# A change to a kernel

A Trainium2 kernel in Tile. Each change is traced through the code before it is run; then its result is given, and at the end why.

## The inputs

From the reference program:

~~~python
D_MODEL = 1024
BATCH = 1
SEQ = 256
DEPTH = 2
DEC_BATCH = 8
DEC_SEQ = 1
PAST_LEN = 1024
PAGE_SIZE = 128
N_A_LAYERS = DEPTH // 2
N_B_LAYERS = DEPTH - N_A_LAYERS
SSM_GROUP = 16
N_SSM_GROUPS = D_MODEL // SSM_GROUP
SSM_STATE = 64
DT_MIN = 1e-3
DT_MAX = 1e-1
DIL_WINDOWS = (128, 512, 2048)
DIL_RATES = (1, 4, 16)
N_DIL = 3
HEADS_PER_GROUP = 8
HEAD_DIM = 64
ATTN_WIDTH = HEADS_PER_GROUP * HEAD_DIM
D_FF = 2816
EPS = 1e-6
NEG = -1e30
kernel_name = 'yoco_s5_dilated_alibi_macaron'
~~~

The reference program's inputs, by name, type and shape:

~~~text
x_prompt: float32 [1, 256, 1024]
x_sample: float32 [8, 1, 1024]
state_ssm_re: float32 [1, 8, 64, 64]
state_ssm_im: float32 [1, 8, 64, 64]
cache_kv_w128: float32 [8, 128, 2, 8, 64]
cache_kv_w512: float32 [8, 512, 2, 8, 64]
cache_kv_w2048: float32 [8, 1024, 2, 8, 64]
norm_ffn1: float32 [2, 1024]
ffn1_w_in: float32 [2, 1024, 5632]
ffn1_w_out: float32 [2, 2816, 1024]
norm_mix: float32 [2, 1024]
norm_ffn2: float32 [2, 1024]
ffn2_w_in: float32 [2, 1024, 5632]
ffn2_w_out: float32 [2, 2816, 1024]
norm_kv: float32 [1024]
norm_final: float32 [1024]
ssm_log_dt: float32 [1, 64]
ssm_lambda_re: float32 [1, 64, 64]
ssm_lambda_im: float32 [1, 64, 64]
ssm_b_re: float32 [1, 64, 64, 16]
ssm_b_im: float32 [1, 64, 64, 16]
ssm_c_re: float32 [1, 64, 16, 64]
ssm_c_im: float32 [1, 64, 16, 64]
ssm_d: float32 [1, 64, 16]
glu_w: float32 [1, 1024, 2048]
glu_b: float32 [1, 2048]
attn_w_q: float32 [1, 1024, 1536]
attn_w_kv: float32 [1024, 3072]
attn_w_o: float32 [1, 512, 1024]
~~~

## The kernel

This version passes the check below. Parts that the changes do not touch are left out, as marked.

~~~python
import math
import numpy as np
import concourse.bass as bass
from concourse import mybir
F32 = mybir.dt.float32
F32R = mybir.dt.float32r
I32 = mybir.dt.int32
AF = mybir.ActivationFunctionType
ALU = mybir.AluOpType
AX = mybir.AxisListType
PSUM = bass.MemoryType.PSUM
P = 128
KC = 8
NPR = 256
NS = 8
N = NPR + NS
HC = 22
GP = 32
EPS = 1e-6
DIL = (1, 4, 16)
NCACHE = (128, 128, 64)
NKEY = (129, 129, 65)
THIRDS = ((0, 8), (8, 15), (15, 22))
KVQ = (("k", 0), ("q", 0), ("k", 1), ("v", 0), ("q", 1), ("k", 2), ("q", 2), ("v", 1),
       ("k", 3), ("q", 3), ("v", 2), ("v", 3))
PAIR_AT = ((0, 0, 1, 2, 4, 7), (0, 0, 1, 2, 4, 10), (0, 0, 1, 2, 4, 13), (0, 0, 1, 2, 5, 8))
NBLK = 4 * (2 * HC * KC + HC * KC) + 16 * KC + 12 * KC + 24 * KC + 8 * 4
def weight_plan():
    plan = []
    def ffn(which, layer):
        for a, b in THIRDS:
            for i in range(a, b):
                for c in (i, HC + i):
                    plan.append((which + "_w_in", layer, [(k, c) for k in range(KC)]))
            for o in range(KC):
                plan.append((which + "_w_out", layer, [(k, o) for k in range(a, b)]))
    ffn("ffn1", 0)
    for k in range(0, KC, 2):
        plan.append(("glu_w", 0, [(k + i, c) for i in range(2) for c in (0, 8, 1, 9)]))
    for o in range(2, KC):
        for c in (o, 8 + o):
            plan.append(("glu_w", 0, [(k, c) for k in range(KC)]))
    ffn("ffn2", 0)
    ffn("ffn1", 1)
    for kind, j in KVQ:
        for g in range(3):
            c = 4 * g + j if kind == "q" else 8 * g + (4 if kind == "v" else 0) + j
            plan.append(("attn_w_q" if kind == "q" else "attn_w_kv", 0, [(k, c) for k in range(KC)]))
    for o in range(0, KC, 2):
        plan.append(("attn_w_o", 0, [(k, o + i) for i in range(2) for k in range(4)]))
    ffn("ffn2", 1)
    return plan
class Program:
    def __init__(self, tc, I, O):
        self.tc, self.nc, self.I, self.O = tc, tc.nc, I, O
        self.plan = weight_plan()
        self.used = 0
        self.conv = []
        self.raws = []
        self.todo = []
        self.woff = 0
        self.uid = 0
        self.queue = []
    def name(self, s):
        self.uid += 1
        return f"{s}_{self.uid}"
    def T(self, pool, shape, tag, dt=F32, bufs=1):
        return pool.tile(list(shape), dt, tag=tag, name=self.name(tag), bufs=bufs)
    def bank(self, tag):
        return self.ps.tile([P, 512], F32, tag=tag, bufs=self.psb[tag], name=self.name(tag))
    def ts(self, out, a, s1, op0, s2=None, op1=None, eng=None):
        e = eng or self.nc.vector
        if op1 is None:
            e.tensor_scalar(out=out, in0=a, scalar1=s1, scalar2=None, op0=op0)
        else:
            e.tensor_scalar(out=out, in0=a, scalar1=s1, scalar2=s2, op0=op0, op1=op1)
    def stt(self, out, a, s, b, op0, op1):
        self.nc.vector.scalar_tensor_tensor(out=out, in0=a, scalar=s, in1=b, op0=op0, op1=op1)
    def tt(self, out, a, b, op, eng=None):
        (eng or self.nc.vector).tensor_tensor(out=out, in0=a, in1=b, op=op)
    def mul(self, out, a, b, eng=None):
        self.tt(out, a, b, ALU.mult, eng)
    def add(self, out, a, b, eng=None):
        self.tt(out, a, b, ALU.add, eng)
    def sub(self, out, a, b, eng=None):
        self.tt(out, a, b, ALU.subtract, eng)
    def later(self, n, fn):
        self.queue.append([n, fn])
    def tick(self):
        due = []
        for q in self.queue:
            q[0] -= 1
        due = [q for q in self.queue if q[0] < 0]
        self.queue = [q for q in self.queue if q[0] >= 0]
        for _, fn in due:
            fn()
    def load(self):
        n = len(self.raws)
        if n == len(self.plan):
            return
        m = len(self.plan[n][2])
        raw = self.T(self.wp, [P, 1024], "wraw", bufs=3)
        src = self.I["w"][self.woff * P * P:(self.woff + m) * P * P]
        self.nc.sync.dma_start(raw[:, :m * P], src.rearrange("(p f) -> p f", p=P))
        self.woff += m
        self.raws.append(raw)
    def high(self):
        n = len(self.conv)
        if n == len(self.plan):
            return
        m = len(self.plan[n][2]) * P
        hi = self.T(self.wp, [P, 1024], "whi", F32R, bufs=3)
        lo = self.T(self.wp, [P, 1024], "wlo", F32R, bufs=3)
        self.nc.scalar.copy(hi[:, :m], self.raws[n][:, :m])
        self.conv.append([(hi[:, i:i + P], lo[:, i:i + P]) for i in range(0, m, P)])
        self.todo.append((lo[:, :m], self.raws[n][:, :m], hi.bitcast(F32)[:, :m]))
    def low(self):
        for t in self.todo:
            self.sub(*t)
            self.load()
        self.todo = []
    def slab(self, name, layer, blocks):
        n = self.used
        assert self.plan[n] == (name, layer, blocks), (self.plan[n], name, layer, blocks)
        self.used += 1
        self.low()
        return self.conv[n]
    def mm3(self, out, blk, act, first, last):
        nc = self.nc
        wh, wl = blk
        ah, al = act
        nc.tensor.matmul(out, wh, ah, start=first, stop=False)
        nc.tensor.matmul(out, wh, al, start=False, stop=False)
        nc.tensor.matmul(out, wl, ah, start=False, stop=last)
    def block(self, name, layer, c, acts, k0=0, tag="mm"):
        w = self.slab(name, layer, [(k0 + k, c) for k in range(len(acts))])
        pt = self.bank(tag)
        for k, a in enumerate(acts):
            self.mm3(pt[:, :N], w[k], a, k == 0, k == len(acts) - 1)
        self.high()
        return pt
    def pair(self, specs, acts, tag="mm", between=None):
# ... lines 143 to 150 left out
        for pt, w in zip(pts, ws):
            self.mm3(pt[:, :N], w[n - 1], acts[n - 1], False, True)
        self.high()
        self.high()
        return pts
    def split(self, pool, tag, src, scale=None, mid=None):
        nc = self.nc
        hi = self.T(pool, [P, N], tag + "h", F32R)
        lo = self.T(pool, [P, N], tag + "l", F32R)
        if scale is None:
            nc.scalar.copy(hi, src)
            if mid is not None:
                mid()
            self.sub(lo, src, hi.bitcast(F32))
        else:
            nc.scalar.activation(hi, src, AF.Copy, scale=scale)
            self.stt(lo, src, scale, hi.bitcast(F32), ALU.mult, ALU.subtract)
        return hi, lo
    def square(self, c, eng=None):
        nc = self.nc
        if c == 0:
            self.ss = self.T(self.wk, [P, N], "ss")
            nc.scalar.activation(self.ss, self.h[0], AF.Square)
        else:
            sq = self.T(self.wk, [P, N], "sq")
            nc.scalar.activation(sq, self.h[c], AF.Square)
            self.add(self.ss, self.ss, sq, eng or (nc.vector if c == KC - 1 else nc.gpsimd))
    def rsqrt(self, r, ms, n):
        v = self.T(self.wk, [P, n], "t1", bufs=2)
        a = self.T(self.wk, [P, n], "t2", bufs=2)
        self.ts(v, ms, EPS, ALU.add)
        self.ts(a.bitcast(I32), v.bitcast(I32), 1, ALU.logical_shift_right)
        self.ts(r.bitcast(I32), a.bitcast(I32), -1, ALU.mult, 0x5F3759DF, ALU.add)
        for _ in range(3):
            self.mul(a, r, r)
            self.stt(a, a, -0.5, v, ALU.mult, ALU.mult)
            self.stt(r, a, 1.5, r, ALU.add, ALU.mult)
    def norm(self, tag="r", pool=None):
        pt = self.bank("aux")
        self.nc.tensor.matmul(pt[:, :N], self.ones, self.ss, start=True, stop=True)
        r = self.T(pool or self.wk, [P, N], tag)
        self.rsqrt(r, pt[:, :N], N)
        return r
    def hg(self, c, which, tag="hg"):
        g = self.gains[:, which, c:c + 1]
        return self.split(self.act, f"{tag}{c}", self.h[c], g)
    def ffn(self, which, layer, hg, post, norm, filler=iter(())):
# ... lines 198 to 200 left out
        for third, (a, b) in enumerate(THIRDS):
            hid = []
            for i in range(a, b):
                t1 = self.T(self.wk, [P, N], "t1", bufs=2) if r is not None else None
                if i == 0:
# ... lines 206 to 208 left out
                    self.mul(t1, pa[:, :N], r)
                    nc.scalar.activation(t1, t1, AF.Silu)
                    self.low()
                    next(filler, None)
                else:
                    pa = self.block(win, layer, i, hg)
                    self.mul(t1, pa[:, :N], r)
                    nc.scalar.activation(t1, t1, AF.Silu)
                    self.low()
                    next(filler, None)
                    pb = self.block(win, layer, HC + i, hg)
                t2 = self.T(self.wk, [P, N], "t2", bufs=2)
                self.mul(t2, pb[:, :N], r)
                self.mul(t2, t2, t1)
                hid.append(self.split(self.act, f"hid{i - a}", t2, mid=self.low if i < b - 1 else None))
                self.low()
                next(filler, None)
            for o in range(KC):
                if o == 0:
# ... lines 228 to 232 left out
                else:
                    pt = pts[1]
                self.stt(self.h[o], pt[:, :N], 0.5, self.h[o], ALU.mult, ALU.add)
                if third == 2:
                    post(o)
                self.low()
                next(filler, None)
    def build(self):
        tc, nc, I = self.tc, self.nc, self.I
        self.psb = {"mm": 4, "aux": 4}
        with (
            tc.tile_pool(name="const", bufs=1) as self.cp,
            tc.tile_pool(name="weights", bufs=1) as self.wp,
            tc.tile_pool(name="acts", bufs=1) as self.act,
            tc.tile_pool(name="work", bufs=1) as self.wk,
            tc.tile_pool(name="ps", bufs=1, space=PSUM) as self.ps,
            tc.manual_schedule(),
        ):
            self.gains = self.cp.tile([P, 8, KC], F32, name="gains")
            nc.scalar.dma_start(self.gains, I["gains"])
            hx = []
            for k in range(2):
                t = self.act.tile([P, KC // 2, N], F32, name=f"h{k}")
                nc.scalar.dma_start(t, I["x"][:, 4 * k:4 * k + 4])
                hx.append(t)
            self.h = [hx[c // 4][:, c % 4] for c in range(KC)]
            self.load()
            self.ones = self.cp.tile([P, P], F32, name="ones")
            nc.vector.memset(self.ones, 1.0 / 1024.0)
            self.ident = self.cp.tile([P, P], F32, name="ident")
            with tc.tile_pool(name="s5", bufs=1) as self.s5:
                self.s5_load()
                fill = self.s5_build()
                self.load()
                self.load()
                hg = []
                for c in range(KC):
                    if c in (1, 3, 5):
                        self.high()
                    hg.append(self.hg(c, 0))
                    self.low()
                for c in range(KC):
                    self.square(c, nc.vector)
                nc.sync.dma_start(self.ident, I["ident"])
                def post(o):
                    self.square(o)
                    if o in (2, 3):
                        self.s5_up(o - 2)
                self.ffn("ffn1", 0, hg, post, self.norm, fill)
                for _ in fill:
                    pass
                hg = self.s5_mixer()
            nxt, kvt = [], []
            with tc.tile_pool(name="kvp", bufs=1) as self.kv:
                def post(o):
                    self.square(o)
                    nxt.append(self.hg(o, 3))
                    g = self.gains[:, 4, o:o + 1]
                    kvt.append(self.split(self.kv, f"hkv{o}", self.h[o], g))
                def norm():
                    self.rkv = self.norm("rkv", self.kv)
                    return self.rkv
                self.ffn("ffn2", 0, hg, post, self.norm)
                hg, nxt2 = nxt, []
                def post(o):
                    self.square(o)
                    nxt2.append(self.hg(o, 5))
                self.attn_load()
                self.ffn("ffn1", 1, hg, post, norm)
                hg = self.attention(nxt2, kvt)
            hy = []
            def post(o):
                self.square(o)
                hy.append(self.T(self.act, [P, N], f"hg{o}h"))
                nc.scalar.activation(hy[o], self.h[o], AF.Copy, scale=self.gains[:, 7, o:o + 1])
            self.ffn("ffn2", 1, hg, post, self.norm)
            r = self.norm()
            for c in range(KC):
                self.mul(hy[c], hy[c], r, nc.gpsimd if c in (2, 5) else None)
                (nc.sync if c % 2 else nc.scalar).dma_start(self.O["y"][:, c], hy[c])
    def s5_load(self):
        nc, I, s5 = self.nc, self.I, self.s5
        self.prm = s5.tile([P, 3, GP], F32, name="prm")
        nc.sync.dma_start(self.prm, I["ssm"])
        self.G = [s5.tile([P, GP, 4, 32], F32, name=f"G{j}") for j in range(2)]
        self.Tm = s5.tile([P, GP, 4, 32], F32, name="Tm")
        for t in self.G:
            nc.vector.memset(t, 0.0)
        self.glub = s5.tile([P, 16], F32, name="glub")
        nc.sync.dma_start(self.glub, I["glub"])
        self.s0 = s5.tile([P, 2, GP, NS], F32, name="s0")
        nc.sync.dma_start(self.s0, I["s0"])
        self.fins = s5.tile([P, 2, GP, NS], F32, name="fins")
        self.inj = [s5.tile([P, GP, P], F32, name=f"inj{j}") for j in range(2)]
        self.rot = [s5.tile([P, GP, 64], F32, name=f"rot{j}") for j in range(2)]
        self.fin = s5.tile([P, 2, GP], F32, name="fin")
        self.ap = [s5.tile([P, GP, 5], F32, name=f"ap{j}") for j in range(2)]
        self.mag4 = s5.tile([P, GP], F32, name="mag4")
        self.ur = [None] * KC
    def fma(self, out, a, s, b, op0, op1, eng):
        self.ts(out, a, s, op0, eng=eng)
        self.tt(out, out, b, op1, eng)
    def exp(self, out, x, tmp, e):
        a, b, c = tmp[:3]
        self.ts(a, x, -87.0, ALU.max, 88.0, ALU.min, e)
        self.ts(b, a, 1.4426950408889634, ALU.mult, 12582912.0, ALU.add, e)
        self.ts(b, b, -12582912.0, ALU.add, eng=e)
        self.fma(c, b, -0.693359375, a, ALU.mult, ALU.add, e)
        self.fma(a, b, 2.12194440e-4, c, ALU.mult, ALU.add, e)
        self.ts(c, a, 1.0 / 5040, ALU.mult, eng=e)
        for k in (1.0 / 720, 1.0 / 120, 1.0 / 24, 1.0 / 6, 0.5, 1.0):
            self.fma(c, c, k, a, ALU.add, ALU.mult, e)
        self.ts(c, c, 1.0, ALU.add, eng=e)
        self.ts(a.bitcast(I32), b, 127.0, ALU.add, 8388608.0, ALU.mult, e)
        self.mul(out, c, a, e)
    def sincos(self, s, c, x, tmp, e):
        nc = self.nc
        C1, C2, C3 = 6.28125, 1.93500518798828125e-3, 3.01991598195675e-7
        for out, shift, add in ((s, 0.0, 0.0), (c, 0.25, math.pi / 2)):
            k, y, z = tmp
            self.ts(k, x, 1.0 / (2 * math.pi), ALU.mult, shift, ALU.add, e)
            self.ts(k, k, 12582912.0, ALU.add, eng=e)
            self.ts(k, k, -12582912.0, ALU.add, eng=e)
            self.fma(y, k, -C1, x, ALU.mult, ALU.add, e)
            self.fma(z, k, -C2, y, ALU.mult, ALU.add, e)
            self.fma(y, k, -C3, z, ALU.mult, ALU.add, e)
            if add:
                self.ts(y, y, add, ALU.add, eng=e)
            self.ts(y, y, -3.1415925, ALU.max, 3.1415925, ALU.min, e)
            nc.scalar.activation(out, y, AF.Sin)
    def cmul(self, o, a, b, t, eng=None):
        self.mul(t[0], a[0], b[0], eng)
        self.mul(t[1], a[1], b[1], eng)
        self.sub(o[0], t[0], t[1], eng)
        self.mul(t[0], a[0], b[1], eng)
        self.mul(t[1], a[1], b[0], eng)
        self.add(o[1], t[0], t[1], eng)
    def s5_build(self):
        nc, I, s5 = self.nc, self.I, self.s5
        pg = nc.gpsimd
        sm = lambda n: s5.tile([P, GP], F32, name=self.name(n))
        li, lr, ldt = self.prm[:, 1], self.prm[:, 0], self.prm[:, 2]
        scr = self.T(s5, [P, 16, GP], "A")
        t = [scr[:, k] for k in range(3)]
        t2 = [scr[:, k] for k in range(10, 13)]
        dt, x, am, den = (scr[:, k] for k in range(3, 7))
        cc = [scr[:, 7 + k] for k in range(2)]
        mag = sm("mag")
        u = [sm("u") for _ in range(2)]
        self.exp(dt, ldt, t, pg)
        self.mul(x, li, dt, pg)
        self.sincos(u[1], u[0], x, t2, pg)
        self.mul(x, lr, dt, pg)
        self.exp(mag, x, t, pg)
        self.mul(den, lr, lr, pg)
        self.mul(t[0], li, li, pg)
        self.add(den, den, t[0], pg)
        yield
        ap = self.ap
        for j in range(2):
            pg.memset(ap[j][:, :, 0], 1.0 - j)
            self.mul(ap[j][:, :, 1], mag, u[j], pg)
        nc.vector.reciprocal(den, den)
        for k in (2, 3, 4):
            self.cmul([ap[j][:, :, k] for j in range(2)], [ap[j][:, :, k - 1] for j in range(2)],
                      [ap[j][:, :, 1] for j in range(2)], t, pg)
        nap = s5.tile([P, GP, 5], F32, name="nap")
        self.ts(nap, ap[1], -1.0, ALU.mult, eng=pg)
        self.ts(am, ap[0][:, :, 1], -1.0, ALU.add, eng=pg)
        for o, (y0, y1, op) in enumerate(((am, ap[1][:, :, 1], ALU.add), (ap[1][:, :, 1], am, ALU.subtract))):
            self.mul(t[0], y0, lr, pg)
            self.mul(t[1], y1, li, pg)
            self.tt(t[0], t[0], t[1], op, pg)
            self.mul(cc[o], t[0], den, pg)
        yield
        qn = self.T(s5, [P, 2, 4, GP], "D0")
        qr = self.T(s5, [P, 2, 4, GP], "dec")
        self.ccs = s5.tile([P, 2, GP], F32, name="ccs")
        for j in range(2):
            nc.scalar.copy(qn[:, j, 3], cc[j])
            nc.scalar.copy(self.ccs[:, j], cc[j])
        for k in (1, 2, 3):
            self.cmul([qn[:, j, 3 - k] for j in range(2)], cc, [ap[j][:, :, k] for j in range(2)], t, pg)
        yield
        for q in range(4):
            for k in range(4):
                nc.scalar.copy(qr[32 * k:32 * k + 32, :, q], qn[32 * q:32 * q + 32, :, k])
            if q % 2:
                yield
        e = [u, [sm("e") for _ in range(2)]]
        tp = [sm("tp") for _ in range(2)]
        for k in range(2):
            self.cmul(e[1], e[0], e[0], tp, pg)
            e = e[::-1]
        rot = self.rot
        for j in range(2):
            pg.memset(rot[j][:, :, 0], 1.0 - j)
        self.mul(t[0], mag, mag, pg)
        self.mul(self.mag4, t[0], t[0], pg)
        pg.memset(self.Tm, 0.0)
        yield
        def rotation():
            e_, m = e, 1
            while m < 64:
                n = min(GP, 256 // m)
                for g in range(0, GP, n):
                    gs = slice(g, g + n)
                    big = [self.T(s5, [P, 256], f"P{j}", bufs=1) for j in range(2)]
                    eb = [e_[0][j][:, gs, None].to_broadcast([P, n, m]) for j in range(2)]
                    self.cmul([rot[j][:, gs, m:2 * m] for j in range(2)], [rot[j][:, gs, 0:m] for j in range(2)], eb,
                              [b[:, :n * m].rearrange("p (a b) -> p a b", b=m) for b in big], pg)
                if m < 32:
                    self.cmul(e_[1], e_[0], e_[0], tp, pg)
                    e_ = e_[::-1]
                m *= 2
                yield
            big = [self.T(s5, [P, GP, NS], f"P{j}", bufs=1) for j in range(2)]
            ab = [ap[j][:, :, 1, None].to_broadcast([P, GP, NS]) for j in range(2)]
            self.cmul([self.fins[:, j] for j in range(2)], [self.s0[:, j] for j in range(2)], ab, big, pg)
            yield
        rots = rotation()
        bbz2 = [[self.T(s5, [P, 4, 32], f"B{i}{j}", bufs=1) for j in range(2)] for i in range(2)]
        g02 = [[self.T(s5, [P, 4, 32], f"C{i}{j}", bufs=1) for j in range(2)] for i in range(2)]
        ni = self.T(s5, [P, 4, 4, 32], "A", bufs=1)
        dd = s5.tile([P, KC, 32], F32, name="dd")
        nc.sync.dma_start(dd, I["dd"])
        for z in (*bbz2[0], *bbz2[1], *g02[0], *g02[1], ni):
            pg.memset(z, 0.0)
        hv = ((slice(0, 64), slice(0, 16)), (slice(64, 128), slice(16, 32)))
        src = {}
        def fetch(c, *names):
            for n in names if c < KC else ():
                src[n] = self.T(s5, {"br": [P, 2, 4, 4, 16], "bc": [P, 4, 4, 16]}[n], n)
                nc.sync.dma_start(src[n], I[n][c])
        fetch(0, "br", "bc")
        def matrices(c):
            bbz, g0 = bbz2[c % 2], g02[c % 2]
            gs = slice(4 * c, 4 * c + 4)
            br, bc = src["br"], src["bc"]
            tn = [self.T(s5, [P, 4, 4, 16], f"D{k}", bufs=1) for k in range(2)]
            qb = [qr[:, j, :, gs, None].to_broadcast([P, 4, 4, 16]) for j in range(2)]
            for o, op in enumerate((ALU.subtract, ALU.add)):
                self.mul(tn[0], br[:, o], qb[0])
                self.mul(tn[1], br[:, 1 - o], qb[1])
                nv = ni.rearrange("p g b t -> p b g t")
                for k in range(2):
                    bs = slice(2 * k, 2 * k + 2)
                    self.tt(nv[:, bs, :, 16 * k:16 * k + 16], tn[0][:, bs], tn[1][:, bs], op)
                nc.vector.transpose(self.inj[o][:, gs].rearrange("p g q -> p (g q)"),
                                    ni.rearrange("p g b t -> p (g b t)"))
                yield
            fetch(c + 1, "br")
            tg = [self.T(s5, [P, 4, 4, 16], f"P{k}", bufs=1) for k in range(2)]
            cr, ci = (bc[:, k, :, None, :].to_broadcast([P, 4, 4, 16]) for k in (2, 3))
            pr, pi, npi = (z[:, gs, 1:5, None].to_broadcast([P, 4, 4, 16]) for z in (ap[0], ap[1], nap))
            for o, (y0, y1) in enumerate(((pr, pi), (npi, pr))):
                self.mul(tg[0], cr, y0, pg)
                self.mul(tg[1], ci, y1, pg)
                for ps_, cs in hv:
                    self.sub(self.G[o][ps_, gs, :, cs], tg[0][ps_], tg[1][ps_], pg)
            for ps_, cs in hv:
                nc.scalar.copy(g0[0][ps_, :, cs], bc[ps_, 2])
                nc.scalar.mul(g0[1][ps_, :, cs], bc[ps_, 3], -1.0)
            yield
            tb = [z.rearrange("p a b c -> p (a b c)")[:, :64].rearrange("p (a b) -> p a b", b=16) for z in tg]
            cb = [self.ccs[:, j, gs, None].to_broadcast([P, 4, 16]) for j in range(2)]
            for o, op in enumerate((ALU.subtract, ALU.add)):
                self.mul(tb[0], bc[:, o], cb[0], pg)
                self.mul(tb[1], bc[:, 1 - o], cb[1], pg)
                for ps_, cs in hv:
                    self.tt(bbz[o][ps_, :, cs], tb[0][ps_], tb[1][ps_], op, pg)
            fetch(c + 1, "bc")
            yield
        def lags(c):
            bbz, g0 = bbz2[c % 2], g02[c % 2]
            gs = slice(4 * c, 4 * c + 4)
            kp = self.bank("aux")
            for part in range(2):
                for o in range(2):
                    for j in range(4):
                        if part == 0:
                            out, rhs = kp[32 * j:32 * j + 32, 0:32], g0[o][:, j]
                        else:
                            out = kp[32 * j:32 * j + 32, 32:128]
                            rhs = self.G[o][:, 4 * c + j, 0:3].rearrange("p a b -> p (a b)")
                        nc.tensor.matmul(out, bbz[o][:, j], rhs, start=(o == 0), stop=(o == 1),
                                         tile_position=(0, 32 * j))
            ks = self.T(self.wk, [P, 4, 32], "sq", bufs=1)
            self.add(ks[:, 0], kp[:, 0:32], dd[:, c])
            nc.vector.tensor_copy(ks[:, 1:4], kp[:, 32:128].rearrange("p (a b) -> p a b", b=32))
            yield
            for j in range(4):
                for s in range(4):
                    nc.scalar.copy(self.Tm[32 * s:32 * s + 32, c * 4 + j, s:4], ks[32 * j:32 * j + 32, 0:4 - s])
            yield
        def spread(c):
            m = matrices(c) if c < KC else iter(())
            g = lags(c - 1) if c else iter(())
            for n in range(6):
                next(m, None)
                next(g, None)
                if n in (1, 3):
                    next(rots, None)
                yield
        for c in range(KC + 1):
            yield from spread(c)
    def s5_up(self, c):
        nc = self.nc
        h, g = self.h[c], self.gains[:, 1, c:c + 1]
        if c == 0:
            self.upk = [self.T(self.s5, [P, 4, 80], f"P{j}") for j in range(2)]
            self.selb = {}
            for t in self.upk:
                nc.gpsimd.memset(t, 0.0)
        up = self.upk[c % 2]
        self.ts(up[:, :, 8:72], h[:, :NPR].rearrange("p (m s) -> p s m", s=4), g, ALU.mult)
        self.ts(up[:, 0, 0:8], h[:, NPR:], g, ALU.mult)
        self.ts(up[:, 3, 72:80], h[:, NPR:], g, ALU.mult)
    def s5_sel(self, c, tag):
        nc, up = self.nc, self.upk[c % 2]
        pt = self.selb[c] = self.bank(tag)
        for j in range(4):
            for s in range(4):
                nc.tensor.matmul(pt[32 * s:32 * s + 32, j * 80:j * 80 + 80], self.ident[:, 32 * j:32 * j + 32],
                                 up[:, s], start=True, stop=True, tile_position=(0, 32 * s))
    def s5_scale(self, c, rr):
        u = self.ur[c] = self.T(self.act, [P, 4, 80], f"hg{c}h")
        self.mul(u, self.selb.pop(c)[:, :320].rearrange("p (a b) -> p a b", b=80),
                 rr[:, None, :].to_broadcast([P, 4, 80]))
    def s5_mixer(self):
        nc, wk, s5 = self.nc, self.wk, self.s5
        pg = nc.gpsimd
# ... lines 565 to 567 left out
        pg.memset(sp, 1.0)
        nc.vector.tensor_copy(sp[:, :, 8:72], self.ss[:, :NPR].rearrange("p (m s) -> p s m", s=4))
        for s, c0 in ((0, 0), (3, 72)):
            nc.vector.tensor_copy(sp[:, s, c0:c0 + 8], self.ss[:, NPR:])
        pt = self.bank("aux")
        for s in range(4):
# ... lines 574 to 578 left out
        rr = s5.tile([P, 80], F32, name="rr")
        self.rsqrt(rr, pt[:, :80], 80)
        self.s5_scale(0, rr)
        NB = 2
# ... lines 583 to 585 left out
        def stage_v(c):
# ... lines 587 to 594 left out
            C, S = rot[0][:, gs], rot[1][:, gs]
            tmp = [self.T(wk, [P, 4, 64], f"t{1 + k % 2}", bufs=2) for k in range(4)]
            self.mul(tmp[0], v[0][:, :, 0:64], C)
            self.mul(tmp[1], v[1][:, :, 0:64], S)
            self.add(tmp[0], tmp[0], tmp[1], pg)
            self.mul(tmp[2], v[1][:, :, 0:64], C)
            self.mul(tmp[3], v[0][:, :, 0:64], S)
            self.sub(tmp[2], tmp[2], tmp[3], pg)
            for o in range(2):
                self.add(self.fins[:, o, gs], self.fins[:, o, gs], v[o][:, :, 64:72])
            dec = self.T(s5, [P, 4, 64], "dec")
            nc.scalar.copy(dec, self.mag4[:, gs, None].to_broadcast([P, 4, 64]))
            pg.memset(dec[:, :, 0], 0.0)
            st[c] = tmp, dec
        def stage_scan(c):
            tmp, dec = st.pop(c)
            z = self.T(s5, [P, 2, 4, 64], "A")
            for o in range(2):
                nc.vector.tensor_tensor_scan(
                    out=z[:, o].rearrange("p a b -> p (a b)"), data0=dec.rearrange("p a b -> p (a b)"),
                    data1=tmp[2 * o].rearrange("p a b -> p (a b)"), initial=0.0, op0=ALU.mult, op1=ALU.add)
            st[c] = z
        def stage_x(c):
            z = st.pop(c)
            gs = slice(4 * c, 4 * c + 4)
            C, S = rot[0][:, gs], rot[1][:, gs]
            x = [self.T(s5, [P, 4, 74], f"{'DP'[c % 2]}{o}") for o in range(2)]
            for o in range(2):
                nc.scalar.copy(x[o][:, :, 0:8], self.s0[:, o, gs])
                pg.memset(x[o][:, :, 8], 0.0)
            xr, xi = (x[o][:, :, 9:73] for o in range(2))
# ... lines 626 to 631 left out
            for o in range(2):
                nc.scalar.copy(self.fin[:, o, gs], x[o][:, :, 72])
            st[c] = x
        def stage_y(c):
# ... lines 636 to 653 left out
        def stage_g(c, part=0):
            if c == 0:
                glu.extend(self.bank("mm") for _ in range(2 * NB))
            if c % 2 == 0:
                self.gw = self.slab("glu_w", 0, cols(c))
            w = self.gw[4 * (c % 2):4 * (c % 2) + 4]
            for i in range(2 * NB):
                self.mm3(glu[i][:, :N], w[i], acc[c], c == 0, c == KC - 1)
            if c % 2:
                self.high()
                self.low()
        def out(o, pv, pz):
            t1 = self.T(wk, [P, N], "t1", bufs=2)
            t2 = self.T(wk, [P, N], "t2", bufs=2)
            self.ts(t2, pz[:, :N], self.glub[:, 8 + o:9 + o], ALU.add)
            nc.scalar.activation(t2, t2, AF.Tanh, scale=0.5)
            self.ts(t1, pv[:, :N], self.glub[:, o:o + 1], ALU.add, 0.5, ALU.mult)
            self.stt(t1, t2, 1.0, t1, ALU.add, ALU.mult)
            self.add(self.h[o], self.h[o], t1)
            self.square(o)
            hg.append(self.hg(o, 2))
            self.low()
        ys = {}
        for t in range(KC + 2):
            if 1 <= t <= KC:
                stage_x(t - 1)
            if t >= 2:
                acc.append(self.split(self.act, f"hid{t - 2}", ys.pop(t - 2)))
            if t < KC:
                stage_v(t)
            if 1 <= t <= KC:
                ys[t - 1] = stage_y(t - 1)
            for c in ((1, 2, 3), (4, 5), (6, 7))[t] if t < 3 else ():
                self.s5_scale(c, rr)
# ... lines 688 to 692 left out
            if t < KC:
                stage_scan(t)
        nc.sync.dma_start(self.O["sp"], self.fin)
        nc.sync.dma_start(self.O["ss"], self.fins)
        specs = lambda o: [("glu_w", 0, o, 0), ("glu_w", 0, 8 + o, 0)]
        w7 = self.gw
        def last():
            for i in range(2 * NB):
                self.mm3(glu[i][:, :N], w7[4 + i], acc[7], False, True)
            self.high()
        p2 = self.pair(specs(2), acc, "aux", last)
        for o in range(NB):
# ... lines 705 to 709 left out
    def attn_load(self):
        nc, I, kv = self.nc, self.I, self.kv
        self.bias = kv.tile([P, 1152], F32, name="bias")
        nc.sync.dma_start(self.bias, I["bias"])
        self.sbias = kv.tile([P, 323], F32, name="sbias")
        nc.sync.dma_start(self.sbias, I["sbias"])
        self.dmask = kv.tile([P, 8, 64], F32, name="dmask")
        nc.sync.dma_start(self.dmask, I["dmask"])
        self.sel = kv.tile([P, 4], F32, name="sel")
        nc.sync.dma_start(self.sel, I["sel"])
        self.SS = [kv.tile([P, 323], F32, name=f"SS{q}") for q in range(2)]
        self.vs = kv.tile([P, 4, 3, NS], F32, name="vs")
        self.pn = kv.tile([P, 4, 3, NS], F32, name="pn")
        self.pr = kv.tile([P, 2, 3, 4], F32, name="pr")
# ... lines 724 to 727 left out
    def load_k(self, j):
        nc, kv, I = self.nc, self.kv, self.I
        for q in range(2):
            for g in range(3):
                t = self.T(kv, [P, 4, NKEY[g]], f"kc{g}", bufs=2)
                nc.sync.dma_start(t, I[f"kc{g}"][j, q])
                self.kc[j, q, g] = t
    def load_v(self, n):
        nc, kv, I = self.nc, self.kv, self.I
        q, i = divmod(n, 3)
        v = self.T(kv, [P, 4, 512], "vc", bufs=3)
        src = I[f"vc{(0, 1, 2)[i]}"][:, 4 * q:4 * q + 4]
        nc.sync.dma_start(v[:64] if i == 2 else v, src)
        self.vc.append(v)
    def kvq(self, kind, g, j, acts, t):
        nc, kv = self.nc, self.kv
        if kind == "q":
            pt = self.block("attn_w_q", 0, 4 * g + j, acts)
            x = self.T(kv, [P, N], f"q{g}", bufs=2)
            self.stt(x, pt[:, :N], 0.125, self.rq, ALU.mult, ALU.mult)
            self.low()
            t[kind, g] = x
# ... lines 750 to 754 left out
        self.low()
        nc.sync.dma_start(self.O["kv"][b], x)
        if kind == "k":
            t[kind, g] = x
            return
        nc.gpsimd.tensor_copy(self.vs[:, j, g], x[:, NPR:])
        def tokens():
            vt = self.T(kv, [P, 2, P], f"vt{g}", bufs=2)
            z = self.bank("aux")
            for k in range(2):
                nc.tensor.transpose(z[:, k * P:(k + 1) * P], x[:, k * P:(k + 1) * P], self.ident)
            nc.scalar.copy(vt, z[:, :256].rearrange("p (a b) -> p a b", b=P))
            t[kind, g] = vt
        self.later(1, tokens)
    def sample_q(self, j, t):
        nc, kv = self.nc, self.kv
        qb = t["qb"] = self.T(kv, [P, 3, NS, 32], "qb")
        nc.gpsimd.memset(qb, 0.0)
        for g in range(3):
            for k in range(2):
                ps_ = slice(64 * k, 64 * k + 64)
                nc.gpsimd.tensor_copy(qb[ps_, g, :, 2 * j + k], t["q", g][ps_, NPR:])
            for q in range(2):
                nc.gpsimd.tensor_copy(self.kc[j, q, g][:, :, 128 if g == 0 else 0],
                                      t["k", g][:, NPR + 4 * q:NPR + 4 * q + 4])
    def sample_scores(self, j, t):
        nc = self.nc
        for q in range(2):
            pt = self.bank("aux")
            for g, c0 in enumerate((0, 194, 129)):
                kc = self.kc.pop((j, q, g))
                for b in range(4):
                    nc.tensor.matmul(pt[32 * b:32 * b + 32, c0:c0 + NKEY[g]], t["qb"][:, g, 4 * q + b], kc[:, b],
                                     start=True, stop=True, tile_position=(0, 32 * b))
            self.add(self.SS[q], self.sbias if j == 0 else self.SS[q], pt[:, :323])
        if j < 3:
            self.load_k(j + 1)
    def softmax(self, *ss):
        nc, kv = self.nc, self.kv
        ms = [self.T(kv, [P, 1], "m", bufs=4) for _ in ss]
        ls = [self.T(kv, [P, 1], "l", bufs=4) for _ in ss]
        for s, m, l in zip(ss, ms, ls):
            nc.vector.tensor_reduce(out=m, in_=s, axis=AX.X, op=ALU.max, negate=True)
            nc.scalar.activation(s, s, AF.Exp, bias=m, accum_out=l)
        for s, l in zip(ss, ls):
            nc.vector.reciprocal(l, l)
            self.ts(s, s, l, ALU.mult)
    def scores(self, j, k, t):
        nc, kv = self.nc, self.kv
# ... lines 804 to 813 left out
        s0 = self.T(kv, [P, 384], "S0", bufs=2)
        self.stt(s1[:, 0:512], self.bias[:, 0:512], sl, b0[:, :512], ALU.mult, ALU.add)
        self.stt(s1[:, 512:768], self.bias[:, 512:768], sl, b1[:, :256], ALU.mult, ALU.add)
        self.stt(s0, self.bias[:, 768:1152], sl, b2[:, :384], ALU.mult, ALU.add)
        self.softmax(s1, s0)
        t["p", k] = s1, s0
    def turn(self, k, t):
        nc, kv = self.nc, self.kv
        s1, s0 = t["p", k]
        pt = self.T(kv, [P, 3, 384], "PT", bufs=3)
        for g in range(3):
            z = self.bank("aux")
            nc.tensor.transpose(z[:, 0:128], s0[:, g * P:(g + 1) * P], self.ident)
            for kk in range(2):
                nc.tensor.transpose(z[:, 128 + kk * P:256 + kk * P],
                                    s1[:, g * 256 + kk * P:g * 256 + (kk + 1) * P], self.ident)
            (nc.vector.tensor_copy if g == 1 else nc.scalar.copy)(pt[:, g], z[:, :384])
        t["pt", k] = pt
    def values(self, j, t):
# ... lines 833 to 842 left out
        hi, lo = self.mg[j]
        nc.scalar.copy(hi[:, :NPR], z[:, :NPR])
        self.sub(lo[:, :NPR], z[:, :NPR], hi.bitcast(F32)[:, :NPR])
    TILES = ((0, 128), (195, 128), (130, 64))
    NEW = (128, 194, 129)
    def sample_probs(self):
        nc = self.nc
        self.softmax(*self.SS)
        for q in range(2):
            for g, c in enumerate(self.NEW):
                self.ts(self.pr[:, q, g], self.sel, self.SS[q][:, c:c + 1], ALU.mult)
    def sample_turn(self):
        nc, kv = self.nc, self.kv
        self.spT = []
        for q in range(2):
            z = self.bank("aux")
            for i, (c0, n) in enumerate(self.TILES):
                nc.tensor.transpose(z[:n, i * P:(i + 1) * P], self.SS[q][:, c0:c0 + n], self.ident)
            pT = self.T(kv, [P, 384], "spT", bufs=2)
            nc.scalar.copy(pT[:, 0:256], z[:, 0:256])
# ... lines 863 to 872 left out
    def sample_values(self, q):
        nc, kv = self.nc, self.kv
        o = self.bank("aux")
        for i, (c0, n) in enumerate(self.TILES):
            v = self.vc[3 * q + i]
            for b in range(4):
                nc.tensor.matmul(o[32 * b:32 * b + 32, :], self.spT[q][:n, i * P + 32 * b:i * P + 32 * b + 32],
                                 v[:n, b], start=(i == 0), stop=(i == 2), tile_position=(0, 32 * b))
            if q == 0:
                self.load_v(3 + i)
        om = self.om[q] = self.T(kv, [P, 8, 64], "om", bufs=2)
        self.mul(om, o.rearrange("p (a b) -> p a b", b=64), self.dmask)
# ... lines 885 to 907 left out
        def head_pair(j, at):
            for n, fn in zip(at, (lambda: self.scores(j, 0, t[j]), lambda: self.sample_q(j, t[j]),
                                  lambda: self.sample_scores(j, t[j]),
                                  lambda: (self.turn(0, t[j]), self.scores(j, 1, t[j])),
                                  lambda: self.turn(1, t[j]), lambda: self.values(j, t[j]))):
                self.later(n, fn)
# ... lines 914 to 988 left out
def _pair(a):
    a = a.reshape((GP, 2, 64) + a.shape[2:])
    a = np.moveaxis(a, 0, 2)
    return a.reshape((P, GP) + a.shape[3:])
def _arrays(v):
    A = dict(_tables())
# ... lines 995 to 1003 left out
    bc = [_pair(v["ssm_b_re"][0]), _pair(v["ssm_b_im"][0]),
          _pair(v["ssm_c_re"][0].transpose(0, 2, 1)), _pair(v["ssm_c_im"][0].transpose(0, 2, 1))]
    A["bc"] = np.stack(bc, 1).reshape(P, 4, KC, 4, 16).transpose(2, 0, 1, 3, 4)
    br = np.stack(bc[:2], 0).reshape(2, 4, 32, KC, 4, 16).transpose(3, 2, 0, 1, 4, 5)
    A["br"] = np.tile(br, (1, 4, 1, 1, 1, 1))
# ... lines 1009 to 1022 left out
_OUT = {"y": (P, KC, N), "kv": (24, P, N), "sp": (P, 2, GP), "ss": (P, 2, GP, NS)}
def kernel(**inputs):
# ... lines 1025 to 1030 left out
    I = {k: nc.dram_tensor(f"in_{k}", a.shape, mybir.dt.from_np(a.dtype), kind="ExternalInput").ap()
         for k, a in arrays.items()}
    I["w"] = nc.dram_tensor("in_w", (NBLK * P * P,), F32, kind="ExternalInput").ap()
    O = {k: nc.dram_tensor(f"out_{k}", s, F32, kind="ExternalOutput").ap() for k, s in _OUT.items()}
# ... lines 1035 to 1051 left out
    def unpair(a):
        a = a.reshape((2, 64, GP) + a.shape[2:])
        return np.moveaxis(a, 2, 0).reshape((64, 64) + a.shape[3:])
# ... lines 1055 to 1062 left out
~~~

## The check

Each version is built for the chip and then run in the instruction-level simulator with its race detector on. The run must end, and the outputs must be finite and agree with the reference within bounds. A version can fail by a data race, a semaphore race, a deadlock, NaN or inf, wrong values, a read of memory that it has not written, or a refusal by the build. The simulator fills memory that was never written with NaN and refuses most reads of bytes that still belong to an earlier tile. Tile gives a tile its slot at its first write; tiles of one tag take their slots in the order in which the code first writes them, while other ready work may be reordered; a deadlock over slots is found when the kernel is built.

## Change 1, to the kernel above

~~~diff
--- before.py
+++ after.py
@@ -23,6 +23,7 @@
 THIRDS = ((0, 8), (8, 15), (15, 22))
 KVQ = (("k", 0), ("q", 0), ("k", 1), ("v", 0), ("q", 1), ("k", 2), ("q", 2), ("v", 1),
        ("k", 3), ("q", 3), ("v", 2), ("v", 3))
+PARAM_STEPS = 8
 PAIR_AT = ((0, 0, 1, 2, 4, 7), (0, 0, 1, 2, 4, 10), (0, 0, 1, 2, 4, 13), (0, 0, 1, 2, 5, 8))
 NBLK = 4 * (2 * HC * KC + HC * KC) + 16 * KC + 12 * KC + 24 * KC + 8 * 4
 def weight_plan():
@@ -248,6 +249,7 @@
             tc.tile_pool(name="ps", bufs=1, space=PSUM) as self.ps,
             tc.manual_schedule(),
         ):
+            nc.scalar.preload_act_table(AF.Silu)
             self.gains = self.cp.tile([P, 8, KC], F32, name="gains")
             nc.scalar.dma_start(self.gains, I["gains"])
             hx = []
@@ -256,24 +258,26 @@
                 nc.scalar.dma_start(t, I["x"][:, 4 * k:4 * k + 4])
                 hx.append(t)
             self.h = [hx[c // 4][:, c % 4] for c in range(KC)]
-            self.load()
             self.ones = self.cp.tile([P, P], F32, name="ones")
             nc.vector.memset(self.ones, 1.0 / 1024.0)
             self.ident = self.cp.tile([P, P], F32, name="ident")
             with tc.tile_pool(name="s5", bufs=1) as self.s5:
+                self.prm = self.s5.tile([P, 3, GP], F32, name="prm")
+                nc.sync.dma_start(self.prm, I["ssm"])
+                for _ in range(3):
+                    self.load()
                 self.s5_load()
+                nc.sync.dma_start(self.ident, I["ident"])
                 fill = self.s5_build()
-                self.load()
-                self.load()
+                next(fill)
                 hg = []
                 for c in range(KC):
-                    if c in (1, 3, 5):
-                        self.high()
                     hg.append(self.hg(c, 0))
                     self.low()
-                for c in range(KC):
+                    if c in (0, 2, 4):
+                        self.high()
                     self.square(c, nc.vector)
-                nc.sync.dma_start(self.ident, I["ident"])
+                next(fill)
                 def post(o):
                     self.square(o)
                     if o in (2, 3):
@@ -312,12 +316,8 @@
                 (nc.sync if c % 2 else nc.scalar).dma_start(self.O["y"][:, c], hy[c])
     def s5_load(self):
         nc, I, s5 = self.nc, self.I, self.s5
-        self.prm = s5.tile([P, 3, GP], F32, name="prm")
-        nc.sync.dma_start(self.prm, I["ssm"])
         self.G = [s5.tile([P, GP, 4, 32], F32, name=f"G{j}") for j in range(2)]
         self.Tm = s5.tile([P, GP, 4, 32], F32, name="Tm")
-        for t in self.G:
-            nc.vector.memset(t, 0.0)
         self.glub = s5.tile([P, 16], F32, name="glub")
         nc.sync.dma_start(self.glub, I["glub"])
         self.s0 = s5.tile([P, 2, GP, NS], F32, name="s0")
@@ -345,21 +345,18 @@
         self.ts(c, c, 1.0, ALU.add, eng=e)
         self.ts(a.bitcast(I32), b, 127.0, ALU.add, 8388608.0, ALU.mult, e)
         self.mul(out, c, a, e)
-    def sincos(self, s, c, x, tmp, e):
-        nc = self.nc
+    def wrap(self, y, x, shift, add, tmp, e):
         C1, C2, C3 = 6.28125, 1.93500518798828125e-3, 3.01991598195675e-7
-        for out, shift, add in ((s, 0.0, 0.0), (c, 0.25, math.pi / 2)):
-            k, y, z = tmp
-            self.ts(k, x, 1.0 / (2 * math.pi), ALU.mult, shift, ALU.add, e)
-            self.ts(k, k, 12582912.0, ALU.add, eng=e)
-            self.ts(k, k, -12582912.0, ALU.add, eng=e)
-            self.fma(y, k, -C1, x, ALU.mult, ALU.add, e)
-            self.fma(z, k, -C2, y, ALU.mult, ALU.add, e)
-            self.fma(y, k, -C3, z, ALU.mult, ALU.add, e)
-            if add:
-                self.ts(y, y, add, ALU.add, eng=e)
-            self.ts(y, y, -3.1415925, ALU.max, 3.1415925, ALU.min, e)
-            nc.scalar.activation(out, y, AF.Sin)
+        k, z = tmp
+        self.ts(k, x, 1.0 / (2 * math.pi), ALU.mult, shift, ALU.add, e)
+        self.ts(k, k, 12582912.0, ALU.add, eng=e)
+        self.ts(k, k, -12582912.0, ALU.add, eng=e)
+        self.fma(y, k, -C1, x, ALU.mult, ALU.add, e)
+        self.fma(z, k, -C2, y, ALU.mult, ALU.add, e)
+        self.fma(y, k, -C3, z, ALU.mult, ALU.add, e)
+        if add:
+            self.ts(y, y, add, ALU.add, eng=e)
+        self.ts(y, y, -3.1415925, ALU.max, 3.1415925, ALU.min, e)
     def cmul(self, o, a, b, t, eng=None):
         self.mul(t[0], a[0], b[0], eng)
         self.mul(t[1], a[1], b[1], eng)
@@ -374,51 +371,63 @@
         li, lr, ldt = self.prm[:, 1], self.prm[:, 0], self.prm[:, 2]
         scr = self.T(s5, [P, 16, GP], "A")
         t = [scr[:, k] for k in range(3)]
-        t2 = [scr[:, k] for k in range(10, 13)]
+        t2 = [scr[:, k] for k in range(10, 12)]
+        ys = [scr[:, k] for k in range(12, 14)]
         dt, x, am, den = (scr[:, k] for k in range(3, 7))
         cc = [scr[:, 7 + k] for k in range(2)]
         mag = sm("mag")
         u = [sm("u") for _ in range(2)]
+        nc.vector.memset(self.G[0], 0.0)
+        pg.memset(self.G[1], 0.0)
         self.exp(dt, ldt, t, pg)
         self.mul(x, li, dt, pg)
-        self.sincos(u[1], u[0], x, t2, pg)
-        self.mul(x, lr, dt, pg)
-        self.exp(mag, x, t, pg)
         self.mul(den, lr, lr, pg)
         self.mul(t[0], li, li, pg)
         self.add(den, den, t[0], pg)
+        self.wrap(ys[1], x, 0.0, 0.0, t2, pg)
+        self.wrap(ys[0], x, 0.25, math.pi / 2, t2, pg)
+        self.mul(x, lr, dt, pg)
+        self.exp(mag, x, t, pg)
         yield
+        nc.vector.reciprocal(den, den)
+        for j in range(2):
+            nc.scalar.activation(u[j], ys[j], AF.Sin)
         ap = self.ap
         for j in range(2):
             pg.memset(ap[j][:, :, 0], 1.0 - j)
             self.mul(ap[j][:, :, 1], mag, u[j], pg)
-        nc.vector.reciprocal(den, den)
-        for k in (2, 3, 4):
-            self.cmul([ap[j][:, :, k] for j in range(2)], [ap[j][:, :, k - 1] for j in range(2)],
-                      [ap[j][:, :, 1] for j in range(2)], t, pg)
-        nap = s5.tile([P, GP, 5], F32, name="nap")
-        self.ts(nap, ap[1], -1.0, ALU.mult, eng=pg)
         self.ts(am, ap[0][:, :, 1], -1.0, ALU.add, eng=pg)
         for o, (y0, y1, op) in enumerate(((am, ap[1][:, :, 1], ALU.add), (ap[1][:, :, 1], am, ALU.subtract))):
             self.mul(t[0], y0, lr, pg)
             self.mul(t[1], y1, li, pg)
             self.tt(t[0], t[0], t[1], op, pg)
             self.mul(cc[o], t[0], den, pg)
-        yield
+        for k in (2, 3, 4):
+            self.cmul([ap[j][:, :, k] for j in range(2)], [ap[j][:, :, k - 1] for j in range(2)],
+                      [ap[j][:, :, 1] for j in range(2)], t, pg)
         qn = self.T(s5, [P, 2, 4, GP], "D0")
+        tq = [self.T(s5, [P, 3, GP], f"P{j}") for j in range(2)]
         qr = self.T(s5, [P, 2, 4, GP], "dec")
         self.ccs = s5.tile([P, 2, GP], F32, name="ccs")
+        self.cmul([qn[:, j, 1:4] for j in range(2)], [cc[j][:, None].to_broadcast([P, 3, GP]) for j in range(2)],
+                  [ap[j][:, :, 1:4].rearrange("p g k -> p k g") for j in range(2)], tq, pg)
         for j in range(2):
-            nc.scalar.copy(qn[:, j, 3], cc[j])
-            nc.scalar.copy(self.ccs[:, j], cc[j])
-        for k in (1, 2, 3):
-            self.cmul([qn[:, j, 3 - k] for j in range(2)], cc, [ap[j][:, :, k] for j in range(2)], t, pg)
-        yield
+            pg.tensor_copy(qn[:, j, 0], cc[j])
+            pg.tensor_copy(self.ccs[:, j], cc[j])
+        nap = s5.tile([P, GP, 5], F32, name="nap")
+        self.ts(nap, ap[1], -1.0, ALU.mult, eng=pg)
+        src = {}
+        def fetch(c, *names):
+            for n in names if c < KC else ():
+                src[n] = self.T(s5, {"br": [P, 2, 4, 4, 16], "bc": [P, 4, 4, 16]}[n], n)
+                nc.sync.dma_start(src[n], I[n][c])
+        fetch(0, "br", "bc")
+        for _ in range(PARAM_STEPS):
+            yield
         for q in range(4):
             for k in range(4):
-                nc.scalar.copy(qr[32 * k:32 * k + 32, :, q], qn[32 * q:32 * q + 32, :, k])
-            if q % 2:
-                yield
+                nc.scalar.copy(qr[32 * (3 - k):32 * (3 - k) + 32, :, q], qn[32 * q:32 * q + 32, :, k])
+            yield
         e = [u, [sm("e") for _ in range(2)]]
         tp = [sm("tp") for _ in range(2)]
         for k in range(2):
@@ -430,7 +439,6 @@
         self.mul(t[0], mag, mag, pg)
         self.mul(self.mag4, t[0], t[0], pg)
         pg.memset(self.Tm, 0.0)
-        yield
         def rotation():
             e_, m = e, 1
             while m < 64:
@@ -441,11 +449,12 @@
                     eb = [e_[0][j][:, gs, None].to_broadcast([P, n, m]) for j in range(2)]
                     self.cmul([rot[j][:, gs, m:2 * m] for j in range(2)], [rot[j][:, gs, 0:m] for j in range(2)], eb,
                               [b[:, :n * m].rearrange("p (a b) -> p a b", b=m) for b in big], pg)
+                    if m > 2:
+                        yield
                 if m < 32:
                     self.cmul(e_[1], e_[0], e_[0], tp, pg)
                     e_ = e_[::-1]
                 m *= 2
-                yield
             big = [self.T(s5, [P, GP, NS], f"P{j}", bufs=1) for j in range(2)]
             ab = [ap[j][:, :, 1, None].to_broadcast([P, GP, NS]) for j in range(2)]
             self.cmul([self.fins[:, j] for j in range(2)], [self.s0[:, j] for j in range(2)], ab, big, pg)
@@ -459,12 +468,6 @@
         for z in (*bbz2[0], *bbz2[1], *g02[0], *g02[1], ni):
             pg.memset(z, 0.0)
         hv = ((slice(0, 64), slice(0, 16)), (slice(64, 128), slice(16, 32)))
-        src = {}
-        def fetch(c, *names):
-            for n in names if c < KC else ():
-                src[n] = self.T(s5, {"br": [P, 2, 4, 4, 16], "bc": [P, 4, 4, 16]}[n], n)
-                nc.sync.dma_start(src[n], I[n][c])
-        fetch(0, "br", "bc")
         def matrices(c):
             bbz, g0 = bbz2[c % 2], g02[c % 2]
             gs = slice(4 * c, 4 * c + 4)
@@ -528,14 +531,17 @@
         def spread(c):
             m = matrices(c) if c < KC else iter(())
             g = lags(c - 1) if c else iter(())
-            for n in range(6):
+            for n in range(5):
                 next(m, None)
-                next(g, None)
-                if n in (1, 3):
+                if n:
+                    next(g, None)
+                if n == 2:
                     next(rots, None)
                 yield
         for c in range(KC + 1):
             yield from spread(c)
+        for _ in rots:
+            yield
     def s5_up(self, c):
         nc = self.nc
         h, g = self.h[c], self.gains[:, 1, c:c + 1]
~~~

### Trace

1. Diff, hunk by hunk.
 - `PARAM_STEPS = 8` is new.
 - `preload_act_table(AF.Silu)` is new on ScalarE.
 - `build`: `prm` and its DMA move ahead of three `load()` calls (tag `wraw`, 3 slots). The `ident` DMA moves earlier. `next(fill)` runs twice around the `hg` loop, and `high()` and `square` move inside that loop.
 - `s5_load` loses `prm` and the memsets of `G`.
 - `sincos` becomes `wrap`, with scratch `t2` = scr 10-11 and `ys` = scr 12-13.
 - `s5_build`: memsets of `G`, Sin after a yield, one wide `cmul` for `qn` with new `tq` on tags `P0`/`P1`, a reversed `qn` index, and `fetch` moved up.
 - `rotation` yields inside the group loop when `m > 2`.
 - `spread` makes 5 trips, with `next(rots)` only at `n == 2`. A tail drains `rots`.

2. Does `preload_act_table` write any memory? It takes only a function name, and the Trainium skill says an ACTIVATE uses a table set loaded by a separate instruction. No tile is touched. Whether that name exists is not printed, so nothing is decided from it.

3. Who writes `prm` before its first read? `nc.sync.dma_start(self.prm, I["ssm"])` now stands in `build`, before `fill = self.s5_build()`. `self.s5` is open by then, so the name is bound.

4. Weight slots. Three loads fill the three `wraw` slots. At c=0, `low()` has an empty `todo`, then `high()` converts raw 0. At c=1, `low()` subtracts and calls `load()`, whose fourth raw waits for raw 0's readers, which already precede it. The highs at c=2 and c=4 are flushed at c=3 and c=5. Three `whi`/`wlo` pairs fit bufs=3. The loop therefore makes the same three conversions as before.

5. Is `square` still accumulated correctly? c=0 writes `ss`, and c=1..7 write `sq` and add it on VectorE. `sq` has one slot, read by the add before the next write. This is the same sum with another interleaving.

6. `wrap`. Both calls read `x` = li*dt before `self.mul(x, lr, dt, pg)` overwrites it. `ys[1]` gets the sine argument and `ys[0]` the shifted cosine argument. `activation(u[j], ys[j], AF.Sin)` then gives u[0]=cos and u[1]=sin, as before. Slots 10-13 of `scr` do not overlap `dt, x, am, den` (3-6) or `cc` (7-8). `t` may be reused by `exp`, since `den` already holds its sum.

7. The `qn` index. New: `qn[:, j, k]` = cc·a^k for k=1..3 and cc at k=0, and the copy goes to partitions `32*(3-k)`. Old: `qn[:, j, 3-k]` = cc·a^k, copied to `32*k'` with k'=3-k. Partition block 3-k receives power k either way. Shapes are [P,3,GP] for the output, the broadcast, the rearranged `ap` and `tq`. Starts 0, 32, 64 and 96 are quadrant starts.

8. `G`: `G[0]` is zeroed on VectorE and `G[1]` on GpSimd, both in SBUF. Both are traced before the GpSimd `sub` writes in `matrices`, so dependencies order them.

9. Does `fill` end before `s5_up` takes `P0`/`P1` for `upk`? Yields of `rotation`: m=4 one, m=8 one, m=16 two (n=16), m=32 four (n=8), end one, total nine. Nine spreads consume nine, so the tail adds none. Yields of `fill`: 1+8+4+45=58, two of them spent in `build`, leaving 56. In `ffn`, assuming the hidden lines keep the two fillers per `i` that the printed branch shows, calls before `post(2)` of the last third number 24+22+14+2=62. The generator is exhausted in time.

10. `ks` shares tag `sq` (1 slot) and lives across a yield of `lags`. The last `lags` runs in spread 8, at calls 53-54 of `ffn`, while `post(0)` comes after call 60. No `square` falls between.

11. Tags `P0`/`P1`, bufs=1 each, are used by `tq`, by `big` in `rotation` and by `tg` in `matrices`. `tq` ends inside its own step. Does a `big` come between two uses of a `tg`? By hand for c=0:
 - n=0: `next(m)` does o=0 and yields.
 - n=1: `next(m)` does o=1 and yields.
 - n=2: `next(m)` runs `fetch(c + 1, "br")`, allocates `tg = [self.T(s5, [P, 4, 4, 16], f"P{k}", bufs=1) ...]`, writes it with `self.mul(tg[0], cr, y0, pg)`, then yields.
 - n=2, still: `next(rots, None)` allocates `big` on `P0` and `P1` and runs m=1, 2 and 4 on GpSimd, yielding after m=4.
 - n=3: `next(m)` forms `tb` as views of the same `tg` and does `self.mul(tb[0], bc[:, o], cb[0], pg)` and the two `tt` reads.

12. What did the old trip order do? It took `rots` at n=1, before `tg` exists, and at n=3, after the `tb` work. The conflict is new.

13. Follow the slots. `big[0]`'s first write needs the only `P0` slot, which belongs to `tg[0]`. `tg[0]` is released after all its accessors, and the `tb` instructions are accessors. Those come later in code than the `big` write, on the same engine, GpSimd. In code order GpSimd stands at the `cmul` for m=1, waiting for a release that needs GpSimd instructions behind it. That is a cycle.

14. Could reordering free it? `tb` reads only `bc`, `ccs` and its own scratch, so it does not depend on `rot`; a scheduler free to hoist it would break the cycle. The context contains `tc.manual_schedule()`, whose name suggests that code order is kept, though its exact behaviour is not printed. The values would survive a hoist, since `tb` is written before it is read.

15. Middle and last trips. c=4 has the same pattern, with `big` from a later group between `tg` and `tb`. c=8 has `m = iter(())`, so no `tg` is live. The cycle is met first at c=0.

16. Left out: parts of `ffn`, `pair` and `s5_mixer`; nothing above needs them beyond the call count in step 9.

17. Weighing: every rewritten value traces to the old one. The one failing place is `if n == 2: next(rots, None)`, which asks for the single `P0`/`P1` slots while `tg` still has uses ahead on the same engine. The forecast is a slot deadlock found at build, with the remaining doubt being whether the scheduler may hoist the `tb` work.

Verdict before the run: it deadlocks (chance of passing: 17 in 100).

### Result

The version deadlocked.

~~~text
DeadlockException: Deadlock detected!
Tile P0_153_922 (needed by I-924, InstTensorTensor from kernel.py::81) is waiting for a slot of tag 'P0' of pool 's5' (bufs=1); all of that tag's slots are held by P0_151_908.
Tile bc_164_1000 (needed by I-1001, InstDMACopy from kernel.py::423) is waiting for a slot of tag 'bc' of pool 's5' (bufs=1); all of that tag's slots are held by bc_46_314.
If the tiles on a line above must be live at the same time, raise bufs= for their tag or give some of them another tag.
  line 1041, in kernel: with tile.TileContext(nc) as tc:
~~~

## Trying a fix

Steps 11 to 13 found this: `P0_153_922` is the first `big[0]` of `rotation`, taken at `n == 2`, and its holder `P0_151_908` is `tg[0]`. The `bc` line follows, because `bc_46_314` still has the stalled `tb` readers. A repair must take `rots` after the `tb` step, at `n == 3`.

~~~diff
--- before.py
+++ after.py
@@ -536,5 +536,5 @@
                 if n:
                     next(g, None)
-                if n == 2:
+                if n == 3:
                     next(rots, None)
                 yield
~~~

At `n == 3` the `tb` work is traced before `big` is written, so `tg` can be released, and the next `tg` comes only after that `big` is finished. Each of the nine spreads still takes `rots` once, so the nine steps and the 58 yields of `fill` stay. No tile is added. The remaining risk is a second fault in the reordered start or in the left-out lines, which seems small. Chance of passing: 90 in 100.

The patched version passed the check.

The run confirms that moving the `rots` trip cures the fault for the check, with the rest of the change kept; the patched version was not run on a chip. It gives up only the place of `big` between `tg` and `tb`. "A repair must take `rots` after the `tb` step" is too strong: by code order `n == 1`, before `tg` exists, would also keep the two apart, though no run tried it.

## Why change 1 failed

The rule comes from the message: a tile waits while all slots of its tag are held, so on a tag with `bufs=1` a new tile may be first written only after the last use of the earlier one in code order, when both run on one in-order stream. Before the change, `if n in (1, 3)` protected these lines: both trips fell outside the stretch from the first write of `tg` to its last use. The patched `n == 3` does so again, because `next(m, None)` stands before `next(rots, None)` in the trip.

On a chip. The build stops while the instructions are being ordered, so no program exists and nothing reaches a chip.

The trace in hindsight. The forecast was right. Steps 11 to 13 decided it, and step 12's account of the old trips n=1 and n=3 recounts correctly. Step 9's counts also hold: 9 yields of `rotation`, 58 of `fill`, 56 left against 62 calls. The patched version keeps these counts, since each spread still advances `rots` once.

Step 1 is false on one point: it says that `high()` moves inside the `hg` loop, but the old loop already called it there, at c = 1, 3 and 5; only its place in the loop body and the values of `c` changed, and no later step rests on this.

Step 14 left open whether the `tb` work could be hoisted, guessing from the name `manual_schedule`; the result settles that it was not. Steps 9 and 10 rest on the left-out lines of `ffn` for the call count, although step 16 names only step 9. Step 13 did not foresee the second blocked tile, `bc_164_1000`.

To carry over. When a change moves the trip at which interleaved generators advance, list which tags each holds slots of across its yields, and check that no generator first writes a new tile of such a tag, with all its slots held, while the release it needs still waits for uses that stand behind that write, as on the same engine.
